# A change to a kernel

A Trainium2 kernel in raw Bass. Each change is traced through the code before it is run; then its result is given, and at the end why.

## The inputs

From the reference program:

~~~python
D_MODEL = 2048
BATCH = 1
SEQ = 512
DEPTH = 1
HEAD_DIM = 64
ATTN_HEADS = 16
ATTN_KV_HEADS = 4
ATTN_GROUP = ATTN_HEADS // ATTN_KV_HEADS
ATTN_WIDTH = ATTN_HEADS * HEAD_DIM
KV_WIDTH = ATTN_KV_HEADS * HEAD_DIM
WINDOW = 128
BLOCK = 128
RWKV_HEADS = 16
RWKV_HEAD_SIZE = 64
RWKV_WIDTH = RWKV_HEADS * RWKV_HEAD_SIZE
DECAY_RANK = 64
ICLR_RANK = 64
VRES_RANK = 32
GATE_RANK = 160
SHIFT_WIDTH = 3 * RWKV_WIDTH + DECAY_RANK + ICLR_RANK + GATE_RANK
FFN_HIDDEN = -(-8 * D_MODEL // (3 * 256)) * 256
IN_SPLITS = (ATTN_WIDTH, KV_WIDTH, KV_WIDTH, SHIFT_WIDTH, D_MODEL, D_MODEL)
N_IN = sum(IN_SPLITS)
NORM_EPS = 1e-5
LNX_EPS = 64e-5
kernel_name = 'hybrid_swa_sink_alibi_rwkv7_gated_swiglu'
_drawn_inputs = setup_inputs
def setup_inputs(seed: int = 0) -> dict:
    key = jax.random.key(seed)
    ks = jax.random.split(key, 32)
    L, D, C = DEPTH, D_MODEL, RWKV_WIDTH
    def nrm(k, shape, scale):
        return jax.random.normal(k, shape, jnp.float32) * scale
    def uni(k, shape, lo, hi):
        return jax.random.uniform(k, shape, jnp.float32, lo, hi)
    return {
        'x': nrm(ks[0], (BATCH, SEQ, D), 1.0),
        'norm_mix': 1.0 + nrm(ks[1], (L, D), 0.02),
        'norm_ffn': 1.0 + nrm(ks[2], (L, D), 0.02),
        'norm_final': 1.0 + nrm(ks[3], (D,), 0.02),
        'w_in': nrm(ks[4], (L, D, N_IN), D ** -0.5),
        'attn_sinks': nrm(ks[5], (L, ATTN_HEADS), 0.5),
        'tshift_mix': uni(ks[6], (L, SHIFT_WIDTH), 0.0, 1.0),
        'decay_up': nrm(ks[7], (L, DECAY_RANK, C), 0.1 * DECAY_RANK ** -0.5),
        'decay_bias': uni(ks[8], (L, C), -5.0, 1.0),
        'iclr_up': nrm(ks[9], (L, ICLR_RANK, C), 0.1 * ICLR_RANK ** -0.5),
        'iclr_bias': nrm(ks[10], (L, C), 0.1),
        'gate_up': nrm(ks[11], (L, GATE_RANK, C), GATE_RANK ** -0.5),
        'k_k': 0.85 + nrm(ks[12], (L, C), 0.05),
        'k_a': 1.0 + nrm(ks[13], (L, C), 0.05),
        'r_k': nrm(ks[14], (L, RWKV_HEADS, RWKV_HEAD_SIZE), 0.1),
        'lnx_w': 1.0 + nrm(ks[15], (L, C), 0.02),
        'lnx_b': nrm(ks[16], (L, C), 0.02),
        'vres_down': nrm(ks[17], (L - 1, D, VRES_RANK), D ** -0.5),
        'vres_mix': uni(ks[18], (L - 1, VRES_RANK), 0.0, 1.0),
        'vres_up': nrm(ks[19], (L - 1, VRES_RANK, C), VRES_RANK ** -0.5),
        'vres_bias': 1.0 + nrm(ks[20], (L - 1, C), 0.1),
        'w_branch_attn': nrm(ks[21], (L, ATTN_WIDTH, D), ATTN_WIDTH ** -0.5),
        'w_branch_rwkv': nrm(ks[22], (L, C, D), C ** -0.5),
        'w_out': nrm(ks[23], (L, D, D), D ** -0.5),
        'ffn_gate': nrm(ks[24], (L, D, FFN_HIDDEN), D ** -0.5),
        'ffn_up': nrm(ks[25], (L, D, FFN_HIDDEN), D ** -0.5),
        'ffn_down': nrm(ks[26], (L, FFN_HIDDEN, D), FFN_HIDDEN ** -0.5),
    }
def setup_inputs(seed=0):
    import zlib
    import numpy as np
    out = dict(_drawn_inputs(seed))
    spreads = {}
    factors = {'norm_mix': 4.288,
     'norm_ffn': 13.488,
     'norm_final': 25.405,
     'attn_sinks': 154.244,
     'decay_up': 22.786,
     'iclr_up': 4.41,
     'iclr_bias': 4.307,
     'k_k': 45.403,
     'k_a': 3.442,
     'lnx_w': 64.0,
     'lnx_b': 64.0}
    for name, (base, spread) in spreads.items():
        noise = np.random.default_rng([zlib.crc32(name.encode()), seed]).standard_normal(out[name].shape)
        drawn = base * np.exp(spread * noise) if base else spread * noise
        out[name] = __import__('jax').numpy.asarray(drawn.astype(out[name].dtype))
    for name, factor in factors.items():
        out[name] = (out[name] * factor).astype(out[name].dtype)
    return out
~~~

## The kernel

This version passes the check below. Parts that the changes do not touch are left out, as marked.

~~~python
import math
from contextlib import ExitStack
import numpy as np
import concourse.bass as bass
from concourse import mybir
P = 128
D_MODEL, T_SEQ = 2048, 512
KD = D_MODEL // P
HEADS, HD = 16, 64
KV_HEADS = 4
GROUP = HEADS // KV_HEADS
WIDTH = HEADS * HD
KV_WIDTH = KV_HEADS * HD
PAIRS = WIDTH // P
BLOCK = 128
OPERAND_ALIGN = 1024
NB = T_SEQ // BLOCK
CHUNK = 64
LEVELS = 5
BASE = 8
BASE_LEVELS = 2
SOLVE_LEVELS = LEVELS - BASE_LEVELS
assert BASE == 2 << BASE_LEVELS
HALF = P // 2
LAMBDA = math.exp(-0.5)
DECAY_RANK, ICLR_RANK, GATE_RANK = 64, 64, 160
FFN_HIDDEN = -(-8 * D_MODEL // (3 * 256)) * 256
GROUPS_F = 4
FG = FFN_HIDDEN // P // GROUPS_F
NORM_EPS, LNX_EPS = 1e-5, 64e-5
POOL_OUT = 6
OUT_PARTS = ((6, 9), (0, 3), (9, 12), (3, 6), (12, 16))
assert sum(b - a for a, b in OUT_PARTS) == KD
HALF_T = T_SEQ // 2
SLOT = KD * P
DSLOT = FG * P
QUARTER = SLOT // 4
LOW_PIECES = 4
STAGES = KV_HEADS // 2
ATT_TILES = 2 + GROUP
LOW0 = STAGES * ATT_TILES
N_LOW = 3
RW0 = LOW0 + N_LOW
RW_TILES = 7
# ... lines 45 to 47 left out
FGRP = 2 * FG + KD
C_MUK, C_MUR, C_MUV, C_DB, C_IB, C_KK, C_KA, C_RK, C_LW, C_LB = range(10)
NCST = 10
UNITS = 2 * NB
VECTOR_LOW = 4
ATT_FILL = ({"first": 8, "scores": 4, "probs0": 4, "probs1": 4, "out": 10},
            {"first": 8, "scores": 2, "probs0": 2, "probs1": 2, "out": 4})
FILL_TILE0 = (ATT_TILES, LOW0, RW0)
for _g in range(STAGES):
    assert (NB * (sum(ATT_FILL[_g].values()) - ATT_FILL[_g]["first"]) + ATT_FILL[_g]["first"]
            == (FILL_TILE0[_g + 1] - FILL_TILE0[_g]) * KD)
FILL = {"prep": 4, "tok": 3, "gram": 2, "solve": 3, "base": 7, "level_a": 2, "level_b": 1, "join_a": 2, "join_b": 2,
# ... lines 60 to 64 left out
def index(i, per, off):
    return i * per + off, off % 2, i * (per // 2) + off // 2
def first_piece(s, q):
    return 2 * q + s + 1 if q < 2 else 5 + s
def ffn_index(g, i, off):
    off += FFN0
    return g * FGRP + i * 2 + off, off % 2, g * (FGRP // 2) + i + off // 2
class Arena:
    def __init__(self, nc, at):
        self.nc, self.at = nc, at
    def __call__(self, name, shape, dt=mybir.dt.float32):
        size = int(np.prod(shape)) * (1 if dt == mybir.dt.uint8 else 4)
        t = self.nc.alloc_sbuf_tensor_at(name, [P] + list(shape), dt, offset=self.at)
        self.at += -(-size // 32) * 32
        return t
def build_layer(nc, xT, w_slots, w_ups, w_gu, w_down, norms, pair_cst, low_mu,
                sinks, consts, scan_lq, level_masks, att_cst, out):
    f32, f32r, u8 = mybir.dt.float32, mybir.dt.float32r, mybir.dt.uint8
    ALU, ACT = mybir.AluOpType, mybir.ActivationFunctionType
    AX = mybir.AxisListType.X
    MUL, ADD, SUB = ALU.mult, ALU.add, ALU.subtract
    V, A, PE = nc.vector, nc.scalar, nc.tensor
    gates_dram = nc.dram_tensor("gates_dram", (4 * PAIRS, P, T_SEQ), f32, kind="Internal").ap()
    y_dram = nc.dram_tensor("y_dram", (2 * PAIRS, P, T_SEQ), f32, kind="Internal").ap()
    x2_dram = nc.dram_tensor("x2_dram", (KD, P, T_SEQ), f32, kind="Internal").ap()
# ... lines 90 to 93 left out
    keep = Arena(nc, -(-small.at // OPERAND_ALIGN) * OPERAND_ALIGN)
    raw = [keep(f"raw{s}", [SLOT]) for s in range(2)]
    whi = [keep(f"whi{s}", [SLOT], f32r) for s in range(2)]
    wlo = [keep(f"wlo{s}", [SLOT], f32r) for s in range(2)]
# ... lines 98 to 107 left out
    X = start("X", [KD, T_SEQ])
    sq = [start(f"sq{i}", [T_SEQ]) for i in range(5)]
    sqsum = start("sqsum", [T_SEQ])
    qkv = Arena(nc, front.at)
    qT = [qkv(f"qT{g}", [GROUP, T_SEQ]) for g in range(STAGES)]
    vtok = [qkv(f"vtok{g}", [NB, P]) for g in range(STAGES)]
    assert qkv.at <= start.at
    att = Arena(nc, start.at)
    kT = [att(f"kT{g}", [T_SEQ]) for g in range(STAGES)]
    vT = [att(f"vT{g}", [T_SEQ]) for g in range(STAGES)]
    pT = att("pT", [2, 2, T_SEQ])
# ... lines 119 to 147 left out
    Y = rw("Y", [2, NB, P])
# ... lines 149 to 155 left out
    S, SA = rw("S", [P]), rw("SA", [P])
# ... lines 157 to 185 left out
    assert ffn.at <= merged_end
    assert max(rw.at, att.at, early.at, late.at, fend.at) <= nc.sbuf_usable_end
    with ExitStack() as ctx:
        def sem(name):
            return ctx.enter_context(nc.semaphore(name))
        dense = [ctx.enter_context(nc.psum_tensor(f"dense{i}", [P, T_SEQ], f32)) for i in range(2)]
        R = [ctx.enter_context(nc.psum_tensor(f"work{i}", [P, T_SEQ], f32)) for i in range(6)]
        RX, RW, RP = (R[3], R[2]), R[4], (R[5], R[0])
        RL = (R[2], R[0])
        raw_loaded = [sem(f"raw_loaded{s}") for s in range(2)]
        hi_ready, lo_ready = sem("hi_ready"), sem("lo_ready")
        first_raw = [sem(f"first_raw{s}") for s in range(2)]
        first_hi, first_lo, warm = sem("first_hi"), sem("first_lo"), sem("warm")
        tile_done = sem("tile_done")
        evacuated = sem("evacuated")
        cst_loaded, att_loaded, rw_loaded = sem("cst_loaded"), sem("att_loaded"), sem("rw_loaded")
        norms_loaded = sem("norms_loaded")
        x_loaded = [sem(f"x_loaded{g}") for g in range(KD // 2)]
        sq_ready, ss_done = sem("sq_ready"), sem("ss_done")
        sq_used = sem("sq_used")
        ms_ready, rms_ready = sem("ms_ready"), sem("rms_ready")
        h_hi_ready, h_lo_ready = sem("h_hi_ready"), sem("h_lo_ready")
        low_ready, shifted = sem("low_ready"), sem("shifted")
        vt_done, vtok_ready = sem("vt_done"), sem("vtok_ready")
        scores_done, stats_ready, exp_done = sem("scores_done"), sem("stats_ready"), sem("exp_done")
        probs_ready, pt_done, pt_read = sem("probs_ready"), sem("pt_done"), sem("pt_read")
        pv_done, pv_read = sem("pv_done"), sem("pv_read")
        yatt_stored = sem("yatt_stored")
        ups_loaded = [sem(f"ups_loaded{s}") for s in range(2)]
        cp_ready, ups_done, up_read = sem("cp_ready"), sem("ups_done"), sem("up_read")
# ... lines 216 to 228 left out
        join_w_done, join_x_done, join_done = sem("join_w_done"), sem("join_x_done"), sem("join_done")
        join_w_read, join_x_read, join_read = sem("join_w_read"), sem("join_x_read"), sem("join_read")
        g_seen, join_seen = sem("g_seen"), sem("join_seen")
        spread_ready, spread_done, base_ready = (
            sem("spread_ready"), sem("spread_done"), sem("base_ready"))
        m1_done, rhs_ready, m2_done, u_ready = (
            sem("m1_done"), sem("rhs_ready"), sem("m2_done"), sem("u_ready"))
        m3_done, s_ready, sa_ready = sem("m3_done"), sem("s_ready"), sem("sa_ready")
        y_done, y_read = sem("y_done"), sem("y_read")
        var_done, var_read, var_root = sem("var_done"), sem("var_read"), sem("var_root")
        y_fin, y_stored = sem("y_fin"), sem("y_stored")
        gate_ready, gate_stored = sem("gate_ready"), [sem(f"gate_stored{s}") for s in range(2)]
        ystage_loaded = [sem(f"ystage_loaded{h}") for h in range(PAIRS)]
        yb_hi, attn_lo, rwkv_lo = sem("yb_hi"), sem("attn_lo"), sem("rwkv_lo")
        gin_loaded = [sem(f"gin_loaded{s}") for s in range(2)]
        attn_half, merge_read = sem("attn_half"), sem("merge_read")
        mrg_ready, m_hi_ready, m_lo_ready = sem("mrg_ready"), sem("m_hi_ready"), sem("m_lo_ready")
        xin_loaded = [sem(f"xin_loaded{s}") for s in range(2)]
        bank_read = sem("bank_read")
        x2_ready, x2sq_ready, x2_hi, x2_lo, acc_ready = (
            sem("x2_ready"), sem("x2sq_ready"), sem("x2_hi"), sem("x2_lo"), sem("acc_ready"))
        x2_stored = [sem(f"x2_stored{s}") for s in range(2)]
        ss2_done, ms2_ready, rms2_ready = sem("ss2_done"), sem("ms2_ready"), sem("rms2_ready")
        resid_loaded = sem("resid_loaded")
        gate_n_ready, silu_ready, hid_ready, g_hi_ready, g_lo_ready = (
# ... lines 254 to 265 left out
        def first_key(b):
            return 0 if b else BLOCK
        def g_bank(w):
            return ((R[3], R[4]), (R[5], R[0]))[w % 2][w // 2 % 2]
        def by_block(ap):
            return ap.rearrange("p (t n) -> p t n", t=NB)
        def of_head(bank, e):
            return bank[0:CHUNK, e * NB * CHUNK:(e + 1) * NB * CHUNK].rearrange(
                "p (t n) -> p t n", t=NB)
        def R_half(bank):
            return bank[:, 0:NB * HALF].rearrange("p (t n) -> p t n", t=NB)
        def second_halves(ap, level):
            dims = "p t" if len(ap.shape) == 3 else "p"
            split = ap.rearrange(f"{dims} (g two n) -> {dims} g two n", two=2, n=2 << level)
            return split[:, :, :, 1, :] if len(ap.shape) == 3 else split[:, :, 1, :]
        def wide(ap, n):
            return ap.unsqueeze(1).to_broadcast([P, n, ap.shape[-1]])
        def tile_of(buf, m):
            return buf[:, m, :] if isinstance(m, int) else buf[:, bass.ds(m, 1), :].rearrange(
                "p a n -> p (a n)")
        class Fill:
            def __init__(self, step, counts=FILL):
                self.pos, self.step, self.counts = 0, step, counts
            def __call__(self, place):
                for _ in range(self.counts[place]):
                    self.step(self.pos // KD, self.pos % KD)
                    self.pos += 1
        block = ctx.enter_context(nc.Block())
        @block.sync
        def _(sp):
            def load(ix, src=None, cols=SLOT):
                n, s, _ = ix
                src = w_slots[n] if src is None else src
                if not (isinstance(n, int) and n < 2):
                    sp.wait_ge(lo_ready, n - 1)
                sp.dma_start(raw[s][:, 0:cols], src).then_inc(raw_loaded[s], 16)
            sp.dma_start(norm_g[:], norms).then_inc(norms_loaded, 16)
            half = SLOT // 2
            for g in range(KD // 2):
                sp.dma_start(X[:, 2 * g:2 * g + 2, :],
                             xT[2 * g:2 * g + 2].rearrange("k p t -> p k t")).then_inc(x_loaded[g], 16)
                if g < 2:
                    sp.dma_start(raw[g][:, 0:half], w_slots[g][:, 0:half]).then_inc(first_raw[g], 16)
                if g in (3, 5):
                    s = (g - 3) // 2
                    sp.dma_start(raw[s][:, half:SLOT], w_slots[s][:, half:SLOT]).then_inc(raw_loaded[s], 16)
            sp.dma_start(cst[:], consts).then_inc(cst_loaded, 16)
            load(index(0, 2, 2))
            sp.dma_start(lowmu[:], low_mu).then_inc(att_loaded, 16)
            sp.dma_start(att_const[:], att_cst).then_inc(att_loaded, 16)
            sp.dma_start(sink[:], sinks).then_inc(att_loaded, 16)
            for n in range(3, RW0 + 2):
                load(index(0, 2, n))
            sp.wait_ge(pv_read, STAGES * NB)
# ... lines 320 to 325 left out
                sp.wait_ge(ups_done, p + 1)
                sp.dma_start(ups[u][:], w_ups[p]).then_inc(ups_loaded[u], 16)
                for j in range(RW_TILES):
                    load(index(0, 2 * RW_TILES, RW0 + 2 + p * RW_TILES + j))
                    if j == 0 and p:
                        sp.wait_ge(y_fin, p)
                        sp.dma_start(y_dram[p + PAIRS - 1], bonus[:]).then_inc(y_stored, 16)
            sp.wait_ge(y_stored, 16 * PAIRS)
            sp.wait_ge(y_done, PAIRS)
            for h in range(PAIRS):
                end = min(2 * h + 2, KD - 1)
                sp.dma_start(ystage[:, 2 * h:end, :], y_dram[2 * h:end].rearrange("k p t -> p k t")
                             ).then_inc(ystage_loaded[h], 16)
            for s in range(2):
                sp.wait_ge(gate_stored[s], 16 * (2 * PAIRS + 1))
            for m in range(2):
                sp.dma_start(gin[m][:], gates_dram[2 * m:2 * m + 2].rearrange("k p t -> p k t")
                             ).then_inc(gin_loaded[m], 16)
            with sp.Fori(1, KD // 2) as i:
                for u in range(2):
                    m = i * 2 + u
                    load(index(i, 2, MERGE0 + u))
                    sp.wait_ge(merge_read, m - 1)
                    sp.dma_start(gin[u][:], gates_dram[bass.ds(m * 2, 2)].rearrange("k p t -> p k t")
                                 ).then_inc(gin_loaded[u], 16)
# ... lines 351 to 353 left out
            for m in range(2):
                sp.dma_start(xin[m][:], xT[m]).then_inc(xin_loaded[m], 16)
            with sp.Fori(1, KD // 2) as i:
                for u in range(2):
                    m = i * 2 + u
                    load(index(i, 2, OUT0 + u))
                    sp.wait_ge(x2_ready, m - 1)
                    sp.dma_start(xin[u][:], xT[m]).then_inc(xin_loaded[u], 16)
            for s in range(2):
                load(ffn_index(0, 0, s), w_gu[s])
            for s in range(2):
                sp.wait_ge(x2_stored[s], 16 * (KD // 2 + 1))
            def load_down(g):
                with sp.Fori(0, KD // 2) as i:
                    for u in range(2):
                        load(ffn_index(g, i, 2 * FG + u), w_down[g * KD + i * 2 + u], DSLOT)
# ... lines 370 to 386 left out
            for h in range(2):
                for m0, m1 in OUT_PARTS:
                    if m1 <= POOL_OUT:
                        sp.wait_ge(pool_out, h * POOL_OUT + m1)
                    else:
                        sp.wait_ge(out_ready, h * (KD - POOL_OUT) + m1 - POOL_OUT)
                    sp.dma_start(out[m0:m1, :, time_half[h]].rearrange("k p t -> p k t"),
# ... lines 394 to 396 left out
        def _(pool):
            def low_part(ix, cols=SLOT):
                n, s, _ = ix
                pool.wait_ge(hi_ready, n + 1)
                piece = cols // LOW_PIECES
                for i in range(LOW_PIECES):
                    at = slice(i * piece, (i + 1) * piece)
                    done = nc.gpsimd.tensor_tensor(wlo[s][:, at], raw[s][:, at],
                                                   whi[s][:, at].bitcast(f32), SUB)
                done.then_inc(lo_ready, 1)
# ... lines 407 to 436 left out
        def _(act):
# ... lines 438 to 440 left out
            act.sem_inc(y_stored, 16)
            for s in range(2):
                act.sem_inc(gate_stored[s], 16)
                act.sem_inc(x2_stored[s], 16)
            def copy(dst, src, scale=1.0):
                return A.activation(dst, src, ACT.Copy, scale=scale)
            def split(ix, cols=SLOT):
                n, s, h = ix
                act.wait_ge(raw_loaded[s], h * 16 + 16)
                if not (isinstance(n, int) and n < 2):
                    act.wait_ge(tile_done, n - 1)
                copy(whi[s][:, 0:cols], raw[s][:, 0:cols]).then_inc(hi_ready, 1)
            act.wait_ge(warm, 1)
            copy(tmp1[:, 0:1], proj[:, 0:1])
            act.wait_ge(norms_loaded, 16)
            def hi_part(k):
                act.wait_ge(x_loaded[k // 2], 16)
                copy(H_hi[:, k, :], X[:, k, :], norm_g[:, 0, k:k + 1]).then_inc(h_hi_ready, 1)
            def square(k):
                if k >= 5:
                    act.wait_ge(sq_used, k - 4)
                A.activation(sq[k % 5][:], X[:, k, :], ACT.Square).then_inc(sq_ready, 1)
            def first_split(s, q):
                if q % 2 == 0:
                    act.wait_ge((first_raw, raw_loaded)[q // 2][s], 16)
                at = slice(q * QUARTER, (q + 1) * QUARTER)
                copy(whi[s][:, at], raw[s][:, at]).then_inc(first_hi if q < 3 else hi_ready, 1)
            for q in range(4):
                first_split(0, q)
                for k in range(4 * q, 4 * q + 4):
                    hi_part(k)
                if q < 2:
                    first_split(1, q)
            for q in (2, 3):
                first_split(1, q)
            for k in range(6):
                square(k)
            split(index(0, 2, 2))
            act.wait_ge(tile_done, 1)
            copy(kT[0][:], dense[0][:]).then_inc(evacuated, 1)
            for k in range(6, KD):
                square(k)
# ... lines 483 to 489 left out
            for g in range(STAGES):
                def next_tile(tile, k):
                    if k == KD - 1:
                        split(index(0, 2, FILL_TILE0[g] + tile + 2))
                fill = Fill(next_tile, ATT_FILL[g])
                def exps(d, e):
                    W = 2 * (g * NB + d) + e
                    act.wait_ge(stats_ready, W + 1)
                    for h in range(GROUP):
                        p_h = probs[W % 4][:, h, first_key(d):2 * BLOCK]
                        A.activation(p_h, p_h, ACT.Exp,
                                     bias=negmax[W % 4][:, h:h + 1],
                                     accum_out=rowsum[W % 4][:, h:h + 1])
                    A.activation(sinkexp[W % 4][:], sinkexp[W % 4][:], ACT.Exp).then_inc(exp_done, 1)
                def turned(d, e):
                    act.wait_ge(pt_done, 2 * (g * NB + d) + e + 5)
                    if d:
                        copy(pT[:, e, 0, :], R[5][:])
                    copy(pT[:, e, 1, :], R[0][:]).then_inc(pt_read, 1)
# ... lines 509 to 513 left out
                for d in range(NB):
                    D = g * NB + d
# ... lines 516 to 535 left out
            for i in range(PAIRS // 2):
                for u in range(2):
                    p = i * 2 + u
                    c = cp[u]
                    def front_tile(j):
                        split(index(i, 2 * RW_TILES, RW0 + u * RW_TILES + j + 2))
                    def gate_step(tile, k):
                        if k < KD - 1:
                            return
                        n, s, _ = index(i, 2 * RW_TILES, RW0 + u * RW_TILES + 3 + tile)
                        split(index(i, 2 * RW_TILES, RW0 + u * RW_TILES + 3 + tile + 2))
                        act.wait_ge(evacuated, n + 3)
                        A.activation(gout[tile % 2][:], gout[tile % 2][:], ACT.Sigmoid
                                     ).then_inc(gate_ready, 1)
                        act.wait_ge(gate_ready, p * 4 + tile + 1)
                        act.dma_start(gates_dram[p * 4 + tile], gout[tile % 2][:]
                                      ).then_inc(gate_stored[tile % 2], 16)
# ... lines 553 to 613 left out
                            fill("u")
                            fill("state")
                        fill("rhs")
                    fill("u")
                    fill("state")
                    act.wait_ge(y_done, p + 1)
                    copy(kkbuf[:], R[5][:])
                    A.activation(tmp1[:], R[5][:], ACT.Square).then_inc(y_read, 1)
                    fill("y")
                    if p == PAIRS - 1:
                        act.wait_ge(tile_done, MERGE0)
                        for k in range(VECTOR_LOW):
                            act.wait_ge(ystage_loaded[k // 2], 16)
                            copy(H_hi[:, k, :], ystage[:, k, :]).then_inc(yb_hi, 1)
                    act.wait_ge(var_read, p + 2)
                    A.activation(tmp2[:], tmp2[:], ACT.Sqrt).then_inc(var_root, 1)
            for k in range(VECTOR_LOW, KD - 1):
                act.wait_ge(ystage_loaded[k // 2], 16)
                copy(H_hi[:, k, :], ystage[:, k, :]).then_inc(yb_hi, 1)
            act.wait_ge(y_fin, PAIRS)
            copy(H_hi[:, KD - 1, :], bonus[:]).then_inc(yb_hi, 1)
            with act.Fori(0, KD // 2) as i:
                for u in range(2):
                    m = i * 2 + u
                    split(index(i, 2, MERGE0 + u + 2))
                    act.wait_ge(mrg_ready, m + 1)
                    copy(tile_of(M_hi, m), mrg[u][:]).then_inc(m_hi_ready, 1)
            with act.Fori(0, KD // 2) as i:
                for u in range(2):
                    m = i * 2 + u
# ... lines 644 to 651 left out
            def hidden(g, t, cols):
                for u in range(2):
                    if u == 1:
                        hn = g * FG + t
                        act.wait_ge(gate_n_ready, hn + 1)
                        A.activation(gate_s[:], gate_n[:], ACT.Silu).then_inc(silu_ready, 1)
                    split(ffn_index(g, t, u + 2), cols)
                    if u == 1:
                        act.wait_ge(hid_ready, hn + 1)
                        copy(tile_of(G_hi, t), hid[:]).then_inc(g_hi_ready, 1)
            def last_square(m):
                act.wait_ge(fin_ready, m + 1)
                act.wait_ge(acc_ready, m + KD + 1)
                A.activation(fsq[:], tile_of(resid, m), ACT.Square).then_inc(fsq_ready, 1)
            def hidden_tiles(g):
                with act.Fori(0, FG - 1) as t:
                    hidden(g, t, SLOT)
                hidden(g, FG - 1, DSLOT)
# ... lines 670 to 689 left out
                act.wait_ge(tail_mean, h + 1)
                A.activation(tail_ms[h], tail_ms[h], ACT.Sqrt).then_inc(tail_root, 1)
                act.wait_ge(tail_spread, h + 1)
                copy(tail_scale[:, time_half[h]], R[1][:, time_half[h]]).then_inc(scale_copied, 1)
        @block.vector
        def _(dve):
            dve.sem_inc(var_read, 1)
            dve.sem_inc(bank_read, 2)
            dve.sem_inc(acc_ready, 1)
            def fence():
                V.drain()
            V.memset(proj[:, 0:1], 0.0).then_inc(warm, 1)
            dve.wait_ge(norms_loaded, 16)
            V.memset(sqsum[:], 0.0)
            def first_low(s, q):
                if q < 3:
                    dve.wait_ge(first_hi, first_piece(s, q))
                else:
                    dve.wait_ge(hi_ready, s + 1)
                at = slice(q * QUARTER, (q + 1) * QUARTER)
                V.tensor_tensor(wlo[s][:, at], raw[s][:, at], whi[s][:, at].bitcast(f32), SUB
                                ).then_inc(first_lo if q < 3 else lo_ready, 1)
            def add_square(k):
                dve.wait_ge(sq_ready, k + 1)
                fence()
                V.tensor_tensor(sqsum[:], sqsum[:], sq[k % 5][:], ADD).then_inc(sq_used, 1)
            for q in range(4):
                first_low(0, q)
# ... lines 718 to 727 left out
            dve.wait_ge(hi_ready, 3)
            V.tensor_tensor(wlo[0][:], raw[0][:], whi[0][:].bitcast(f32), SUB).then_inc(lo_ready, 1)
            for k in range(6, KD):
                add_square(k)
# ... lines 732 to 736 left out
            dve.wait_ge(evacuated, 4)
            V.tensor_tensor(kT[0][:], kT[0][:], rstd1[:], MUL)
            V.tensor_tensor(vT[0][:], vT[0][:], rstd1[:], MUL)
            def evacuate(dst, n, s):
                dve.wait_ge(tile_done, n + 1)
                V.tensor_tensor(dst, rstd1[:], dense[s][:], MUL).then_inc(evacuated, 1)
            def evacuate_qkv(g, j):
                n = g * ATT_TILES + j
                if j == 0:
                    evacuate(kT[g][:], n, n % 2)
                elif j == 1:
                    evacuate(vT[g][:], n, n % 2)
                else:
                    dve.wait_ge(tile_done, n + 1)
                    V.scalar_tensor_tensor(qT[g][:, j - 2, :], dense[n % 2][:], HD ** -0.5, rstd1[:],
                                           MUL, MUL).then_inc(evacuated, 1)
            def shift(dst, mu, scratch=tmp1):
                fence()
                cur, prev = proj[:, 1:T_SEQ + 1], proj[:, 0:T_SEQ]
                V.tensor_tensor(scratch[:], prev, cur, SUB)
                fence()
                V.scalar_tensor_tensor(dst, scratch[:], mu, cur, MUL, ADD).then_inc(shifted, 1)
# ... lines 759 to 761 left out
            for g in range(STAGES):
                def next_tile(tile, k):
                    if k < KD - 1:
                        return
                    if g + 1 < STAGES:
                        evacuate_qkv(g + 1, tile)
                    else:
                        evacuate(proj[:, 1:T_SEQ + 1], LOW0 + tile, tile % 2)
                        shift(low[tile][:], lowmu[:, tile:tile + 1])
                fill = Fill(next_tile, ATT_FILL[g])
                def stats(d, e):
                    D = g * NB + d
                    W = 2 * D + e
# ... lines 775 to 777 left out
                    dve.wait_ge(pt_done, W + 1)
                    k0 = first_key(d)
                    for h in range(GROUP):
                        V.scalar_tensor_tensor(
                            probs[s][:, h, k0:2 * BLOCK], dist[:, k0:2 * BLOCK],
                            slopes[:, head0 + h:head0 + h + 1],
                            R[1 + 2 * e + h // 2][:, (h % 2) * 2 * BLOCK + k0:(h % 2 + 1) * 2 * BLOCK],
                            MUL, ADD)
                    fence()
                    V.tensor_reduce(rowmax[s][:], probs[s][:, :, k0:2 * BLOCK], AX, ALU.max)
                    fence()
                    sinks_e = sink[:, head0:head0 + GROUP]
                    V.tensor_tensor(rowmax[s][:], rowmax[s][:], sinks_e, ALU.max)
                    fence()
                    V.tensor_scalar(negmax[s][:], rowmax[s][:], -1.0, None, MUL)
                    V.tensor_tensor(sinkexp[s][:], sinks_e, rowmax[s][:], SUB).then_inc(stats_ready, 1)
                def normalise(d, e):
                    W = 2 * (g * NB + d) + e
# ... lines 796 to 800 left out
                    fence()
                    k0 = first_key(d)
                    for h in range(GROUP):
                        p_h = probs[s][:, h, k0:2 * BLOCK]
                        last = V.tensor_scalar(p_h, p_h,
                                               rowinv[s][:, h:h + 1], None, MUL)
# ... lines 807 to 834 left out
            fence()
            V.tensor_reduce(block_of[:], same_block[:].rearrange("p (b i) -> p b i", i=BASE), AX, ALU.max)
            fence()
            V.tensor_copy(same_block[:].rearrange("p (b i) -> p b i", i=BASE),
                          block_of[:].unsqueeze(2).to_broadcast([P, P // BASE, BASE]))
            fence()
            for i in range(PAIRS // 2):
                for u in range(2):
# ... lines 843 to 847 left out
                    def gate_step(tile, k):
                        if k < KD - 1:
                            return
                        dve.wait_ge(gate_stored[tile % 2], (p * 2 + tile // 2) * 16 + 16)
                        evacuate(gout[tile % 2][:], n0 + 3 + tile, (s0 + 3 + tile) % 2)
# ... lines 853 to 883 left out
                    dve.wait_ge(kn_done, p + 1)
                    V.tensor_scalar(tmp1[:], R[3][:], 1e-24, None, ALU.max).then_inc(kn_read, 1)
                    fence()
                    V.tensor_tensor(q, by_block(rbuf[:]), by_block(a_in[:]), MUL)
# ... lines 888 to 985 left out
                    def attn_low(k):
                        dve.wait_ge(yb_hi, k + 1)
                        V.tensor_tensor(H_lo[:, k, :], ystage[:, k, :], H_hi[:, k, :].bitcast(f32), SUB
                                        ).then_inc(attn_lo, 1)
# ... lines 990 to 1004 left out
            for k in range(PAIRS, KD):
                dve.wait_ge(yb_hi, k + 1)
                V.tensor_tensor(H_lo[:, k, :], ystage[:, k, :] if k < KD - 1 else bonus[:],
                                H_hi[:, k, :].bitcast(f32), SUB).then_inc(rwkv_lo, 1)
            with dve.Fori(0, KD // 2) as i:
                for u in range(2):
                    m = i * 2 + u
                    a_bank, b_bank = (dense[1], dense[0]) if u == 0 else (R[0], R[1])
                    dve.wait_ge(gin_loaded[u], i * 16 + 16)
                    dve.wait_ge(attn_half, m + 1)
# ... lines 1015 to 1058 left out
            def down_tile(g, i, u):
                n, s, _ = ffn_index(g, i, 2 * FG + u)
                m = i * 2 + u
                dve.wait_ge(tile_done, n + 1)
                V.tensor_tensor(tile_of(resid, m), tile_of(resid, m), dense[s][:], ADD
                                ).then_inc(bank_read, 1)
# ... lines 1065 to 1073 left out
            def last_down(i, u):
                down_tile(GROUPS_F - 1, i, u)
                V.drain().then_inc(fin_ready, 1)
                dve.wait_ge(fsq_ready, i * 2 + u + 1)
                V.tensor_tensor(facc[:], facc[:], fsq[:], ADD).then_inc(acc_ready, 1)
# ... lines 1079 to 1082 left out
            def tail_down(h):
                dve.wait_ge(half_done, h + 1)
                part = resid[:, KD - 1, time_half[h]]
                V.tensor_tensor(part, part, last_bank[h][:, 0:HALF_T], ADD).then_inc(tail_fin, 1)
            def tail_average(h):
                dve.wait_ge(tail_ss, h + 1)
                V.tensor_scalar(tail_ms[h], R[2 + h][:, 0:2], 1.0 / D_MODEL, NORM_EPS, MUL, ADD
                                ).then_inc(tail_mean, 1)
            def tail_invert(h):
                dve.wait_ge(tail_root, h + 1)
                V.reciprocal(tail_ms[h], tail_ms[h]).then_inc(tail_inverse, 1)
            def scale_out(h, m0, m1):
                dve.wait_ge(tail_spread, h + 1)
                for m in range(m0, m1):
                    V.scalar_tensor_tensor(resid[:, m, time_half[h]], resid[:, m, time_half[h]],
                                           norm_g[:, 2, m:m + 1], R[4 + h][:, 0:HALF_T], MUL, MUL
                                           ).then_inc(out_ready, 1)
# ... lines 1100 to 1111 left out
        def _(pe):
            pe.sem_inc(pt_done, 4)
            pe.sem_inc(ups_done, 2)
            def steps(s, bank, ks, first, last, hi=H_hi, lo=H_lo, w0=0):
                for k in ks:
                    wk = slice((k - w0) * P, (k - w0 + 1) * P)
                    PE.matmul(bank[:], whi[s][:, wk], hi[:, k, :], start=(k == first), stop=False)
                    PE.matmul(bank[:], whi[s][:, wk], lo[:, k, :], start=False, stop=False)
                    done = PE.matmul(bank[:], wlo[s][:, wk], hi[:, k, :], start=False, stop=(k == last))
                return done
            def front_tile(ix):
                n, s, _ = ix
                pe.wait_ge(lo_ready, n + 1)
                pe.wait_ge(evacuated, n + 1)
                steps(s, dense[s], range(KD), 0, KD - 1).then_inc(tile_done, 1)
            def first_steps(s, q):
                if q < 3:
                    pe.wait_ge(first_lo, first_piece(s, q))
                else:
                    pe.wait_ge(lo_ready, s + 1)
                for k in range(4 * q, 4 * q + 4):
                    if s == 0:
                        pe.wait_ge(h_lo_ready, k + 1)
                    done = steps(s, dense[s], [k], 0, KD - 1)
                    if k == KD - 1:
                        done.then_inc(tile_done, 1)
            for q in range(4):
                first_steps(0, q)
                if q < 2:
                    first_steps(1, q)
            for q in (2, 3):
                first_steps(1, q)
            front_tile(index(0, 2, 2))
            pe.wait_ge(cst_loaded, 16)
            pe.wait_ge(sq_used, KD)
            PE.matmul(R[0][:], ones, sqsum[:], start=True, stop=True).then_inc(ss_done, 1)
            for n in range(3, ATT_TILES):
                front_tile(index(0, 2, n))
            for g in range(STAGES):
                def next_tile(tile, k):
                    n, s, _ = index(0, 2, FILL_TILE0[g] + tile)
                    if k == 0:
                        pe.wait_ge(lo_ready, n + 1)
                        pe.wait_ge(evacuated, n + 1)
                    done = steps(s, dense[s], [k], 0, KD - 1)
                    if k == KD - 1:
                        done.then_inc(tile_done, 1)
                fill = Fill(next_tile, ATT_FILL[g])
                def scores(d):
                    if g + d:
                        pe.wait_ge(stats_ready, 2 * (g * NB + d))
                    k0 = first_key(d)
                    for h in range(GROUP):
                        for e in range(2):
                            done = PE.matmul(
                                R[1 + 2 * e + h // 2][:, (h % 2) * 2 * BLOCK + k0:(h % 2 + 1) * 2 * BLOCK],
                                qT[g][heads[e], h, d * BLOCK:(d + 1) * BLOCK],
                                kT[g][heads[e], (d - 1) * BLOCK + k0:(d + 1) * BLOCK],
                                start=True, stop=True)
                    done.then_inc(scores_done, 1)
                def turn(d, e):
                    W = 2 * (g * NB + d) + e
                    pe.wait_ge(probs_ready, W + 1)
                    pe.wait_ge(pt_read, W + 1)
                    for half in range(0 if d else 1, 2):
                        bank = (R[5], R[0])[half]
                        for h in range(GROUP):
                            done = PE.transpose(bank[:, h * BLOCK:(h + 1) * BLOCK],
                                                probs[W % 4][:, h, half * BLOCK:(half + 1) * BLOCK],
                                                ident)
                    done.then_inc(pt_done, 1)
# ... lines 1183 to 1189 left out
                for d in range(NB):
                    D = g * NB + d
# ... lines 1192 to 1202 left out
                    pe.wait_ge(pt_read, 2 * D + 3)
                    seen = range(0 if d else 1, 2)
                    for half in seen:
                        for e in range(2):
# ... lines 1207 to 1210 left out
            for i in range(PAIRS // 2):
                for u in range(2):
                    p = i * 2 + u
                    def tile_ix(j):
                        return index(i, 2 * RW_TILES, RW0 + u * RW_TILES + j)
                    def gate_step(tile, k):
                        n, s, _ = tile_ix(3 + tile)
                        if k == 0:
                            pe.wait_ge(lo_ready, n + 1)
                            pe.wait_ge(evacuated, n + 1)
                        done = steps(s, dense[s], [k], 0, KD - 1)
                        if k == KD - 1:
                            done.then_inc(tile_done, 1)
# ... lines 1224 to 1243 left out
                    for bank, src in ((R[1], icl), (R[2], kap), (R[0], vbuf)):
                        if src is vbuf:
                            pe.wait_ge(shifted, p * 3 + N_LOW + 3)
                        for t in range(NB):
                            at = slice(t * P, (t + 1) * P)
                            if src is vbuf:
                                done = PE.matmul(bank[:, at], src[:, at], head_center,
                                                 start=True, stop=True)
                            else:
                                done = PE.transpose(bank[:, at], src[:, at], ident)
                        done.then_inc(tok_done, 1)
# ... lines 1255 to 1394 left out
            def merge_steps(u, half, ks):
                lo_done, flag = ((attn_lo, attn_half), (rwkv_lo, tile_done))[half]
                pe.wait_ge(lo_ready, MERGE0 + u + 1)
                for k in ks:
                    pe.wait_ge(lo_done, k + 1)
                    done = steps((MERGE0 + u) % 2, halves[u][half], [half * PAIRS + k],
                                 half * PAIRS, half * PAIRS + PAIRS - 1)
                    if k == PAIRS - 1:
                        done.then_inc(flag, 1)
# ... lines 1404 to 1418 left out
            def later_tile(ix, ks=KD, hi=H_hi, lo=H_lo):
                n, s, _ = ix
                pe.wait_ge(lo_ready, n + 1)
                pe.wait_ge(bank_read, n - OUT0 + 1)
                steps(s, dense[s], range(ks), 0, ks - 1, hi, lo).then_inc(tile_done, 1)
            def tile_as_ready(ix, ready, count, depth=KD, hi=H_hi, lo=H_lo):
                n, s, _ = ix
                pe.wait_ge(lo_ready, n + 1)
                pe.wait_ge(bank_read, n - OUT0 + 1)
                pe.wait_ge(ready, count - 1)
                steps(s, dense[s], range(depth - 1), 0, depth - 1, hi, lo)
                pe.wait_ge(ready, count)
                steps(s, dense[s], [depth - 1], 0, depth - 1, hi, lo).then_inc(tile_done, 1)
# ... lines 1432 to 1436 left out
            def down_tiles(g, pairs=KD // 2):
                tile_as_ready(ffn_index(g, 0, 2 * FG), g_lo_ready, g * FG + FG, FG, G_hi, G_lo)
                later_tile(ffn_index(g, 0, 2 * FG + 1), FG, G_hi, G_lo)
                with pe.Fori(1, pairs) as i:
                    for u in range(2):
                        later_tile(ffn_index(g, i, 2 * FG + u), FG, G_hi, G_lo)
# ... lines 1443 to 1459 left out
            last, s_last, _ = ffn_index(GROUPS_F - 1, KD // 2 - 1, 2 * FG + 1)
            def half_tile(h, k0, k1):
                bank, cols = last_bank[h][:, 0:HALF_T], time_half[h]
                for k in range(k0, k1):
                    wk = slice(k * P, (k + 1) * P)
                    PE.matmul(bank, whi[s_last][:, wk], G_hi[:, k, cols], start=(k == 0), stop=False)
                    PE.matmul(bank, whi[s_last][:, wk], G_lo[:, k, cols], start=False, stop=False)
                    done = PE.matmul(bank, wlo[s_last][:, wk], G_hi[:, k, cols], start=False,
                                     stop=(k == FG - 1))
                if k1 == FG:
                    done.then_inc(half_done, 1)
            def tail_sums(h):
                pe.wait_ge(acc_ready, KD + 1 + KD - 1)
                pe.wait_ge(tail_squared, h + 1)
                for b in range(2):
                    tok = slice(h * HALF_T + b * P, h * HALF_T + (b + 1) * P)
                    PE.matmul(R[2 + h][:, b:b + 1], facc[:, tok], ones[:, 0:1], start=True, stop=False)
                    done = PE.matmul(R[2 + h][:, b:b + 1], tail_sq[:, tok], ones[:, 0:1],
                                     start=False, stop=True)
                done.then_inc(tail_ss, 1)
            def tail_broadcast(h):
                pe.wait_ge(tail_inverse, h + 1)
                for bank, at in ((R[4 + h], 0), (R[1], h * HALF_T)):
                    for b in range(2):
                        done = PE.matmul(bank[:, at + b * P:at + (b + 1) * P],
                                         tail_ms[h][:, b:b + 1].to_broadcast([P, P]), ident,
                                         start=True, stop=True)
                done.then_inc(tail_spread, 1)
# ... lines 1488 to 1497 left out
def _tiles(w):
    k, n = w.shape
    return np.ascontiguousarray(w.reshape(k // P, P, n // P, P).transpose(2, 1, 0, 3)).reshape(n // P, P, k)
# ... lines 1501 to 1524 left out
def kernel(**inputs):
# ... lines 1526 to 1552 left out
    w_slots = np.concatenate([w_front, w_branch, _tiles(a["w_out"][0])], 0)
# ... lines 1554 to 1574 left out
    args = {n: nc.dram_tensor(n, v.shape, mybir.dt.from_np(v.dtype), kind="ExternalInput").ap()
            for n, v in arrays.items()}
    out = nc.dram_tensor("out", (KD, P, T_SEQ), mybir.dt.float32, kind="ExternalOutput").ap()
# ... lines 1578 to 1581 left out
~~~

## The check

Each version is built for the chip and then run in the instruction-level simulator with its race detector on. The run must end, and the outputs must be finite and agree with the reference within bounds. A version can fail by a data race, a semaphore race, a deadlock, NaN or inf, wrong values, a read of memory that it has not written, or a refusal by the build. The simulator fills memory that was never written with NaN and refuses most reads of bytes that still belong to an earlier tile. The race detector takes semaphore waits and drains, with what follows from them, as order. Queue order serves between TensorE's matmuls and transposes, except in the row-tile case below; on another engine it does not order a compute instruction's write after an earlier compute instruction's read, whatever the distance. It also counts as data races, when nothing orders them, two engines on one PSUM bank and 32-partition quadrant, reads included; two matmuls from different row tiles of one tiling mode into one bank and quadrant; and two Pool instructions in which different Q7 cores both read or both write the same 16 partitions, the cores being counted from each operand's start partition. A wait on an engine's compute instruction covers its earlier compute instructions. Most reads of SBUF or PSUM bytes last written under another tensor's name are refused, padding included.

## Change 1, to the kernel above

~~~diff
--- before.py
+++ after.py
@@ -196,11 +196,12 @@
         hi_ready, lo_ready = sem("hi_ready"), sem("lo_ready")
         first_raw = [sem(f"first_raw{s}") for s in range(2)]
         first_hi, first_lo, warm = sem("first_hi"), sem("first_lo"), sem("warm")
+        first_row, second_quarter, zeroed = sem("first_row"), sem("second_quarter"), sem("zeroed")
         tile_done = sem("tile_done")
         evacuated = sem("evacuated")
         cst_loaded, att_loaded, rw_loaded = sem("cst_loaded"), sem("att_loaded"), sem("rw_loaded")
         norms_loaded = sem("norms_loaded")
-        x_loaded = [sem(f"x_loaded{g}") for g in range(KD // 2)]
+        rows_loaded = [sem(f"rows_loaded{g}") for g in range(KD // 2)]
         sq_ready, ss_done = sem("sq_ready"), sem("ss_done")
         sq_used = sem("sq_used")
         ms_ready, rms_ready = sem("ms_ready"), sem("rms_ready")
@@ -238,7 +239,6 @@
         var_done, var_read, var_root = sem("var_done"), sem("var_read"), sem("var_root")
         y_fin, y_stored = sem("y_fin"), sem("y_stored")
         gate_ready, gate_stored = sem("gate_ready"), [sem(f"gate_stored{s}") for s in range(2)]
-        ystage_loaded = [sem(f"ystage_loaded{h}") for h in range(PAIRS)]
         yb_hi, attn_lo, rwkv_lo = sem("yb_hi"), sem("attn_lo"), sem("rwkv_lo")
         gin_loaded = [sem(f"gin_loaded{s}") for s in range(2)]
         attn_half, merge_read = sem("attn_half"), sem("merge_read")
@@ -301,10 +301,12 @@
                 sp.dma_start(raw[s][:, 0:cols], src).then_inc(raw_loaded[s], 16)
             sp.dma_start(norm_g[:], norms).then_inc(norms_loaded, 16)
             half = SLOT // 2
+            sp.dma_start(X[:, 0, :], xT[0]).then_inc(first_row, 16)
             for g in range(KD // 2):
-                sp.dma_start(X[:, 2 * g:2 * g + 2, :],
-                             xT[2 * g:2 * g + 2].rearrange("k p t -> p k t")).then_inc(x_loaded[g], 16)
-                if g < 2:
+                k0 = max(2 * g, 1)
+                sp.dma_start(X[:, k0:2 * g + 2, :],
+                             xT[k0:2 * g + 2].rearrange("k p t -> p k t")).then_inc(rows_loaded[g], 16)
+                if g == 1:
                     sp.dma_start(raw[g][:, 0:half], w_slots[g][:, 0:half]).then_inc(first_raw[g], 16)
                 if g in (3, 5):
                     s = (g - 3) // 2
@@ -335,7 +337,7 @@
             for h in range(PAIRS):
                 end = min(2 * h + 2, KD - 1)
                 sp.dma_start(ystage[:, 2 * h:end, :], y_dram[2 * h:end].rearrange("k p t -> p k t")
-                             ).then_inc(ystage_loaded[h], 16)
+                             ).then_inc(rows_loaded[h], 16)
             for s in range(2):
                 sp.wait_ge(gate_stored[s], 16 * (2 * PAIRS + 1))
             for m in range(2):
@@ -450,11 +452,17 @@
                 if not (isinstance(n, int) and n < 2):
                     act.wait_ge(tile_done, n - 1)
                 copy(whi[s][:, 0:cols], raw[s][:, 0:cols]).then_inc(hi_ready, 1)
+            act.dma_start(raw[0][:, 0:QUARTER], w_slots[0][:, 0:QUARTER]).then_inc(first_raw[0], 16)
+            act.dma_start(raw[0][:, QUARTER:2 * QUARTER], w_slots[0][:, QUARTER:2 * QUARTER]
+                          ).then_inc(second_quarter, 16)
             act.wait_ge(warm, 1)
             copy(tmp1[:, 0:1], proj[:, 0:1])
             act.wait_ge(norms_loaded, 16)
             def hi_part(k):
-                act.wait_ge(x_loaded[k // 2], 16)
+                if k == 0:
+                    act.wait_ge(first_row, 16)
+                else:
+                    act.wait_ge(rows_loaded[k // 2], 16)
                 copy(H_hi[:, k, :], X[:, k, :], norm_g[:, 0, k:k + 1]).then_inc(h_hi_ready, 1)
             def square(k):
                 if k >= 5:
@@ -463,6 +471,8 @@
             def first_split(s, q):
                 if q % 2 == 0:
                     act.wait_ge((first_raw, raw_loaded)[q // 2][s], 16)
+                elif (s, q) == (0, 1):
+                    act.wait_ge(second_quarter, 16)
                 at = slice(q * QUARTER, (q + 1) * QUARTER)
                 copy(whi[s][:, at], raw[s][:, at]).then_inc(first_hi if q < 3 else hi_ready, 1)
             for q in range(4):
@@ -623,12 +633,12 @@
                     if p == PAIRS - 1:
                         act.wait_ge(tile_done, MERGE0)
                         for k in range(VECTOR_LOW):
-                            act.wait_ge(ystage_loaded[k // 2], 16)
+                            act.wait_ge(rows_loaded[k // 2], 32)
                             copy(H_hi[:, k, :], ystage[:, k, :]).then_inc(yb_hi, 1)
                     act.wait_ge(var_read, p + 2)
                     A.activation(tmp2[:], tmp2[:], ACT.Sqrt).then_inc(var_root, 1)
             for k in range(VECTOR_LOW, KD - 1):
-                act.wait_ge(ystage_loaded[k // 2], 16)
+                act.wait_ge(rows_loaded[k // 2], 32)
                 copy(H_hi[:, k, :], ystage[:, k, :]).then_inc(yb_hi, 1)
             act.wait_ge(y_fin, PAIRS)
             copy(H_hi[:, KD - 1, :], bonus[:]).then_inc(yb_hi, 1)
@@ -699,6 +709,7 @@
             def fence():
                 V.drain()
             V.memset(proj[:, 0:1], 0.0).then_inc(warm, 1)
+            V.memset(kT[0][:], 0.0).then_inc(zeroed, 1)
             dve.wait_ge(norms_loaded, 16)
             V.memset(sqsum[:], 0.0)
             def first_low(s, q):
@@ -1135,6 +1146,9 @@
                     done = steps(s, dense[s], [k], 0, KD - 1)
                     if k == KD - 1:
                         done.then_inc(tile_done, 1)
+            pe.wait_ge(zeroed, 1)
+            for _ in range(4):
+                PE.matmul(R[1][:], kT[0][:, 0:P], kT[0][:], start=True, stop=True)
             for q in range(4):
                 first_steps(0, q)
                 if q < 2:
~~~

### Trace

1. The diff, hunk by hunk.
 - Semaphores: `first_row`, `second_quarter`, `zeroed` are added, and eight `x_loaded` become eight `rows_loaded`.
 - The eight `ystage_loaded` are removed.
 - SP start: row 0 of `X` gets its own DMA, group 0 then carries row 1 only, and SP loads the first half of `raw` only for g == 1.
 - SP later: the `ystage` DMAs increment `rows_loaded[h]`.
 - ACT start: two DMAs fill `raw[0]` columns 0:512 and 512:1024, and `hi_part` and `first_split` wait on the new names.
 - ACT later: the `ystage` waits become `rows_loaded[k // 2]` at 32.
 - DVE: a memset of `kT[0]`, incrementing `zeroed`.
 - PE: a wait on `zeroed`, then four matmuls from `kT[0]` into `R[1]`.

2. Semaphore total. Three are added and eight removed; the rename is neutral. The count falls by five, so the limit of 256 that the Trainium skill gives is no nearer than before.

3. The `X` rows. `k0 = max(2 * g, 1)` gives 1 for g = 0, so the slice is `X[:, 1:2, :]` from `xT[1:2]`. For g = 1 it is 2:4, for g = 7 it is 14:16. With `X[:, 0, :]` from `xT[0]`, all sixteen rows are written once. The shapes agree: [128,512] for the row, [128,1,512] for group 0, [128,2,512] for the others.

4. Does each reader of `X` wait for the right DMA? `hi_part(0)` waits for `first_row` at 16; `hi_part(1)` waits for `rows_loaded[0]` at 16, which row 1's DMA alone meets at that time. `hi_part(15)` waits for `rows_loaded[7]`. `square(k)` runs on ACT after all sixteen `hi_part` calls, so it has seen every row landed. The DVE lines that make `H_lo` are left out; PE's wait on `h_lo_ready` and their absence from the diff fit a wait on `h_hi_ready`, but nothing further is claimed about them.

5. `raw[0]`, where SLOT = 16·128 = 2048, half = 1024, QUARTER = 512. ACT's DMAs write 0:512 with `first_raw[0]` and 512:1024 with `second_quarter`; SP at g = 3 writes 1024:2048 with `raw_loaded[0]`. `raw[1]` keeps SP's 0:1024 at g = 1 and 1024:2048 at g = 5. In `first_split`, (0,0) waits `first_raw[0]`, (0,1) takes the `elif` and waits `second_quarter`, (1,0) waits `first_raw[1]`, (1,1) needs no new wait because the same half covers it. (0,2) and (1,2) wait `raw_loaded[s]`; (0,3) and (1,3) follow. Each DMA has a semaphore of its own, so no partial count of one can pass for the other.

6. DVE's reads of `raw[0]`. ACT's order is (0,0), (1,0), (0,1), (1,1), (0,2), (0,3), (1,2), (1,3). `first_hi` therefore reads 1, 2, 3, 4, 5 after the first five and 6 after (1,2). `first_piece` asks 1 for (0,0), 2 for (1,0), 3 for (0,1), 4 for (1,1), 5 and 6 for q = 2. Each matches a split that ACT issued after the relevant DMA wait, so DVE inherits the landing.

7. Can the refill of slot 0 overtake the ACT-issued DMAs? `load(index(0, 2, 2))` gives n = 2, s = 0 and waits `lo_ready` at 1. That increment is on DVE's (0,3) piece, which waits `hi_ready` at 1, behind ACT's (0,3), behind both quarter waits. Both DMAs landed and both readers finished. `split` for n = 2 waits `raw_loaded[0]` at 32: 16 from g = 3 and 16 from this load, as before.

8. Does the shared `rows_loaded` let a wait be met by the wrong increment? The second increments are issued only after `sp.wait_ge(y_stored, 16 * PAIRS)` and `sp.wait_ge(y_done, PAIRS)`. The eighth `y_done` comes from PE, which had to pass `h_lo_ready` for all rows and many ACT-made counts first; ACT's waits at 16 lie before those in its stream. So the 16 threshold sees only the X DMA. At 32, the X increment of 16 is already complete, as ACT observed it for k = 1, 3, ..., 15, so the other 16 must be the whole `ystage` DMA. For h = 7, `end` is 15 and row 14 alone is loaded; k = 14 waits `rows_loaded[7]` at 32. PAIRS and KD // 2 are both 8, so the indices fit. There is one pass, and the printed lines clear nothing.

9. Could the new wait at 32 block? SP needs `y_done` at 8, which ACT itself waits for as `p + 1` before reaching the new wait at p = 7. `y_stored` needs 128: 16 from ACT's own increment and seven stores of 16. That is the old condition under another name, and SP issues the eight DMAs without needing ACT's `ystage` splits.

10. The memset of `kT[0]`. `att = Arena(nc, start.at)` is made after `X`, `sq` and `sqsum`, so `kT[0]` begins beyond them, and `qkv.at <= start.at` keeps `qT` and `vtok` below. Might the bytes belong to something live only at the start? The kernel's own `copy(kT[0][:], dense[0][:])` lands there while `X` and `sq` are still being read for k = 6 onwards. `raw`, `whi`, `wlo` are in `keep`. No printed tensor of the opening sequence shares the bytes. The full [128,512] is written under the name that PE reads.

11. PE's dummies. `pe.wait_ge(zeroed, 1)` orders the memset before them. `kT[0][:, 0:P]` is [128,128] fp32, moving [128,512] fp32, output 512 fp32 columns of `R[1]`: exactly one bank, as the Trainium skill's PSUM page limits. Operands are finite zeros. Each has `start=True`, so the four overwrite, in PE queue order.

12. Who touches `kT[0]` and `R[1]` next? ACT's copy waits `tile_done` at 1, incremented by a later PE matmul; that wait covers the earlier dummies, closing the write after read and, through `zeroed`, the write after write. `R[1]` is next seen in `scores`, whose matmuls start afresh and come after waits on `evacuated`; DVE reads them in `stats`, partly left out. No printed access by another engine falls beside the dummies. Row tiles do not meet: the dummies use all 128 rows.

13. DVE and ACT neighbours. The memset precedes `sqsum`'s with disjoint bytes. ACT's two DMAs wait on nothing, SP's opening loads wait on nothing, and DVE's memsets behind `warm` and `zeroed` come before DVE's first wait, so no cycle forms.

14. Weighing. The riskiest new access is the second use of `rows_loaded`, closed by SP's `y_done` wait and the threshold 32; next is the early `kT[0]` memset, closed by `zeroed` and `tile_done`. The remaining doubt is in unprinted lines. The forecast is a pass.

Verdict before the run: it passes the check (chance of passing: 92 in 100).

### Result

The version passed the check. It also gave the right result on a Trainium2 chip.

## Why change 1 passed

A near version failed with a data race:

~~~text
RaceCondition: Single-core race (core 0)
WRITE(sqsum_74) without proper synchronization with prior op READ(sqsum_74) which is PE instruction #4, but this WRITE is only synchronized with PE instructions through #0.
Prior Instruction I-4966 :  PE Matmult out=[dt.float32@work1_set:[[512, 128], [1, 512]]] in=[dt.float32@sqsum_74_set:[[512, 128], [1, 512]], dt.float32@sqsum_74_set:[[512, 128], [1, 128]]] start_tensor_calc=True stop_tensor_calc=True tile_size=(128, 128) tile_position=(0, 0) 
[cut]
~~~

From that version to this one:

~~~diff
--- before.py
+++ after.py
@@ -710,6 +710,7 @@
                 V.drain()
             V.memset(proj[:, 0:1], 0.0).then_inc(warm, 1)
-            V.memset(sqsum[:], 0.0).then_inc(zeroed, 1)
+            V.memset(kT[0][:], 0.0).then_inc(zeroed, 1)
             dve.wait_ge(norms_loaded, 16)
+            V.memset(sqsum[:], 0.0)
             def first_low(s, q):
                 if q < 3:
@@ -1148,5 +1149,5 @@
             pe.wait_ge(zeroed, 1)
             for _ in range(4):
-                PE.matmul(R[1][:], sqsum[:, 0:P], sqsum[:], start=True, stop=True)
+                PE.matmul(R[1][:], kT[0][:, 0:P], kT[0][:], start=True, stop=True)
             for q in range(4):
                 first_steps(0, q)
~~~

The change could most easily have broken at the operand of the four dummy matmuls: a later write to the bytes they read must be ordered after them. Here they read `kT[0]`. Its next printed write is ACT's `copy(kT[0][:], dense[0][:])`, behind `act.wait_ge(tile_done, 1)`. PE makes that increment in `first_steps`, on a matmul issued after the dummies, and by the check's rule a wait on an engine's compute instruction covers its earlier compute instructions. `pe.wait_ge(zeroed, 1)` orders the memset before the reads.

The near version had the dummies read `sqsum`. The message names that pair's read side: PE instruction #4, a Matmult with both inputs from `sqsum`, and a write to `sqsum` synchronized with PE only through #0. The writer's line is not named. Likely it is an `add_square(k)` with k below 6, in lines left out: `add_square` waits only for `sq_ready`, which ACT's early squares raise without waiting for PE. The printed calls, k from 6, stand behind `hi_ready` at 3, whose split waits for `tile_done` at 1.

The reused `rows_loaded` holds because SP issues the second loads after `sp.wait_ge(y_done, PAIRS)`, and readers then ask for 32.

The trace in hindsight. The forecast was right. Step 12 decided it: `tile_done` at 1 covers the dummies before ACT overwrites `kT[0]`, the very order that the near version lacked for `sqsum`. Recounted: five fewer semaphores, `first_hi` reaching 6, `y_stored` at 16 + 7·16 = 128, and 32 on `rows_loaded`. Step 14 ranked `rows_loaded` above the dummies' operand, though the near failure lay at the latter. Steps 4, 8 and 12 partly rest on left-out lines: the `H_lo` writes, PE's `y_done` increment and part of `stats`. The simulator pass settles those doubts for the check, and the chip run gave the right result.

To carry over. When warm-up matmuls are added that read a borrowed buffer, find the next write to that buffer and check that its engine waits, directly or through another engine, for an increment on the last of those matmuls or on a later PE compute instruction or drain; ordering the initial memset before them is not enough.
